# A change to a kernel

A Trainium2 kernel in raw Bass. Each change is traced through the code before it is run; then its result is given, and at the end why.

## The inputs

From the reference program:

~~~python
D_MODEL = 1024
BATCH = 1
SEQ = 256
DEPTH = 2
GRID_W = 64
CTX_LEN = 256
N_MOD = 9
D_FF = 2816
EPS = 1e-6
ROPE_BASE = 10000.0
RET_WIDTH = D_MODEL // 2
RET_HEADS = 4
RET_HEAD_DIM = RET_WIDTH // RET_HEADS
RET_CHUNK = 128
S5_WIDTH = D_MODEL - RET_WIDTH
S5_GROUP = 16
S5_GROUPS = S5_WIDTH // S5_GROUP
S5_STATE = 64
S5_DT_MIN = 0.001
S5_DT_MAX = 0.1
AB_IN_WIDTH = 4 * RET_WIDTH + S5_WIDTH
NA_HEADS = 16
NA_HEAD_DIM = D_MODEL // NA_HEADS
NA_KH_MAX = 8
NA_KW = 16
NA_QBLOCK_W = 16
NA_KSPAN_W = 2 * NA_KW
NEG_INF = -1e30
kernel_name = "hybrid_retention_s5_natten_macaron_dit"
~~~

The reference program's inputs, by name, type and shape:

~~~text
x: float32 [1, 256, 1024]
c: float32 [1, 1024]
ctx: float32 [1, 256, 1024]
c_ctx: float32 [1024]
w_mod: float32 [2, 1024, 9216]
b_mod: float32 [2, 9216]
norm_g: float32 [2, 3, 1024]
ffn_w1: float32 [2, 2, 1024, 5632]
ffn_w2: float32 [2, 2, 2816, 1024]
w_in_ab: float32 [1, 1024, 2560]
w_out_ab: float32 [1, 1024, 1024]
ret_decay_logit: float32 [1, 2, 4]
s5_lam_re: float32 [1, 2, 32, 64]
s5_lam_im: float32 [1, 2, 32, 64]
s5_log_dt: float32 [1, 2, 32]
s5_b_re: float32 [1, 2, 32, 64, 16]
s5_b_im: float32 [1, 2, 32, 64, 16]
s5_c_re: float32 [1, 2, 32, 16, 64]
s5_c_im: float32 [1, 2, 32, 16, 64]
s5_d: float32 [1, 512]
s5_glu_w: float32 [1, 512, 512]
s5_glu_b: float32 [1, 512]
na_w_qkv: float32 [1, 1024, 3072]
na_w_o: float32 [1, 1024, 1024]
na_rpb: float32 [1, 16, 15, 31]
final_g: float32 [1024]
~~~

## The kernel

This version passes the check below. Parts that the changes do not touch are left out, as marked.

~~~python
from contextlib import ExitStack
import numpy as np
import concourse.bass as bass
from concourse import mybir
F32 = mybir.dt.float32
F32R = mybir.dt.float32r
ALU = mybir.AluOpType
ACT = mybir.ActivationFunctionType
AX = mybir.AxisListType
P = 128
D = 1024
KT = D // P
NCTX = 256
NLAT = 256
T = NCTX + NLAT
# ... lines 16 to 19 left out
GRID_W = 64
NH = 16
# ... lines 22 to 35 left out
BASE, SIZE, ORDER = {}, {}, []
_n = 0
for _name, _count in SEGMENTS:
    BASE[_name], SIZE[_name] = _n, _count
# ... lines 40 to 57 left out
MAGIC = 1.5 * 2 ** 23
LN2_HI, LN2_LO = 0.693359375, -2.12194440e-4
TWO_PI = float(np.nextafter(np.float32(2 * np.pi), np.float32(0)))
# ... lines 61 to 63 left out
C_IDENT, C_SWAP, C_COS, C_SIN, C_STEP, C_WINDOW = 0, 128, 256, 512, 768, 896
C_END = 960
def shape_constants():
# ... lines 67 to 72 left out
    for p in range(P):
        pos = (t // GRID_W if p < 64 else t % GRID_W).astype(np.float32)
        ang = (pos * inv[p % 32]).astype(np.float32)
# ... lines 76 to 109 left out
    for n, segment in enumerate(("na_q", "na_k", "na_v")):
# ... lines 111 to 113 left out
def laid_out(x):
# ... lines 115 to 141 left out
    at = hd * RELH * RELW + (5 - p // GRID_W + r) * RELW - 48 + p % GRID_W + c
    rpb = x["na_rpb"].reshape(-1)
# ... lines 144 to 149 stand in the diff
        def sem(name):
            return ctx.enter_context(nc.semaphore(name))
        def sbuf(name, shape, dt=F32, scope=ctx):
            return scope.enter_context(nc.sbuf_tensor(name, shape, dt))
        const = sbuf("const", [P, C_END])
        ones = sbuf("ones", [P, P])
        eps = sbuf("eps", [P, 1])
        mean_c = sbuf("mean_c", [P, 1])
        warm = sbuf("warm", [P, 1])
# ... lines 159 to 170 left out
        half_pi = sbuf("half_pi", [P, 1])
        magic = sbuf("magic", [P, 1])
# ... lines 173 to 190 left out
        with ExitStack() as ffn:
# ... lines 192 to 195 left out
            with ExitStack() as mod:
                mod_raw = sbuf("mod_raw", [P, 2, 2, D], F32, mod)
                mod_junk = sbuf("mod_junk", [P, 2, D], mybir.dt.bfloat16, mod)
        with ExitStack() as start:
# ... lines 200 to 205 stand in the diff
            us = sbuf("us", [P, 16, P], F32, even)
            qk = sbuf("qk", [P, 8, T], F32, even)
            vtok = sbuf("vtok", [P, 4, 512], F32, even)
            sbuf("even_gap", [P, 512], F32, even)
            with ExitStack() as s5:
                tcos = sbuf("tcos", [P, 2, 4, P], F32, s5)
                tsin = sbuf("tsin", [P, 2, 4, P], F32, s5)
# ... lines 213 to 217 left out
                b_in = sbuf("b_in", [P, 2, 32, 16], F32, s5)
# ... lines 219 to 226 left out
                turns = sbuf("turns", [P, 32], F32, s5)
# ... lines 228 to 238 left out
        with ExitStack() as na:
# ... lines 240 to 246 left out
            bias = sbuf("bias", [P, NH, 6, GRID_W], F32, na)
# ... lines 248 to 252 left out
        pe_done = sem("pe_done")
        ps_free = [sem("ps_free0"), sem("ps_free1")]
        mod_in = [sem("mod_in0"), sem("mod_in1")]
        h_in = [sem(f"h_in{n}") for n in range(KT // 2)]
        start_in = [sem(f"start_in{n}") for n in range(KT)]
        start_even, start_hi, start_lo = sem("start_even"), sem("start_hi"), sem("start_lo")
        start_product, start_copied, start_turned = sem("start_product"), sem("start_copied"), sem("start_turned")
        start_gain = sem("start_gain")
        mod_summed, mod_ready = sem("mod_summed"), sem("mod_ready")
        sil_ready, g_split = sem("sil_ready"), sem("g_split")
        sq_ready, sq_summed = sem("sq_ready"), sem("sq_summed")
        total_ready, std_ready = sem("total_ready"), sem("std_ready")
        rstd_ready, rstd_spread = sem("rstd_ready"), sem("rstd_spread")
        scaled_ready, a_hi_ready = sem("scaled_ready"), sem("a_hi_ready")
        a_ready, gain_ready = sem("a_ready"), sem("gain_ready")
        half_done, h_half, sq_part, half_summed = sem("half_done"), sem("h_half"), sem("sq_part"), sem("half_summed")
        open_hi, open_lo = sem("open_hi"), sem("open_lo")
        g_hi_ready, normed_lat = sem("g_hi_ready"), sem("normed_lat")
        dve_chain = sem("dve_chain")
        final_ready = sem("final_ready")
        s5_sem = {n: sem("s5_" + n) for n in (
# ... lines 274 to 276 left out
        ret_sem = {n: sem("ret_" + n) for n in (
            "loads", "gam_in", "qk", "swapped", "rope", "gam", "exp1", "slope", "least", "cross", "exp2", "mask", "s", "p", "o",
            "osq", "kept", "gated", "sum", "std", "rstd", "spread", "mixed", "cast", "mix", "y_split", "ymix")}
        na_sem = {n: sem("na_" + n) for n in (
            "bias", "masked", "s", "added", "max", "exp", "recip", "scaled", "turned", "copied", "o",
            "hi", "mix")}
        out_stored = sem("out_stored")
        piece_in, piece_hi, piece_lo, piece_stored = sem("piece_in"), sem("piece_hi"), sem("piece_lo"), sem("piece_stored")
# ... lines 285 to 290 stand in the diff
        FFN_AT = [slice(t0, T) for t0 in FFN_T0[:3]] + [LAST_AT]
        NORM_T0 = (0, 0, 0, 0, 0, NCTX, NCTX)
        AFTER_NORM = ("ffn0.up0", "s5_in", "ffn1.up0", "ffn2.up0", "na_k", "ffn3.up0")
        def split_halves(segment, n):
            return n - BASE["ffn3.up0"] - 1 if segment.startswith("ffn3") else None
# ... lines 296 to 327 left out
        def last_h_tile(norm):
            return {1: "ffn0.down1", 2: "ab_out", 3: "ffn1.down1", 4: "ffn2.down1", 5: "na_out", 6: "ffn3.down1"}[norm]
# ... lines 330 to 336 left out
        prob = [scaled[:, 0], scaled[:, 1], normed[:, 0], normed[:, 1]]
# ... lines 338 to 343 stand in the diff
        out_at = [bank[0][:, (n % 4) * P:(n % 4) * P + P] for n in range(14)] + [ps_all[:, 0, 0:P], ps_sum[:, 0:P]]
# ... lines 345 to 375 left out
        def q_(name):
            return pt[:, STATE.index(name), :]
# ... lines 378 to 388 stand in the diff
                sp.wait_ge(pe_done, BASE["s5_in"])
                sp.wait_ge(s5_sem["b"], 2)
                sp.dma_start(skip[:].rearrange("p q c -> p (q c)"), i["s5_skip"]).then_inc(s5_sem["skip"], 16)
            if segment == "ffn1.up0":
                sp.wait_ge(ret_sem["ymix"], 4)
                sp.dma_start(cond[:].rearrange("p v c -> p (v c)"), i["cond"]).then_inc(cond_in, 16)
            if segment in BIAS_BESIDE:
                sp.wait_ge(pe_done, BASE["na_k"])
                n = 8 * BIAS_BESIDE.index(segment)
                sp.dma_start(bias[:, n:n + 8].rearrange("p h r c -> p (h r c)"), i["na_bias"][:, n * 384:(n + 8) * 384]
                             ).then_inc(na_sem["bias"], 16)
        @block.sync
        def _(sp):
# ... lines 402 to 424 left out
            def fetch_parts(j):
                sp.wait_ge(pe_done, BASE["ret_in"] + j - 1)
# ... lines 427 to 430 left out
            def retention_input():
                fetch_weights(BASE["ret_in"] + 1, 2048, 1)
                sp.wait_ge(piece_stored, 32 * PIECES)
                for j in range(2, 8):
                    fetch_parts(j)
                    if j <= 3:
# ... lines 437 to 442 stand in the diff
                    if segment == "glu" and slot == 0:
                        continue
                    if early(n, 1):
                        pass
                    elif not (last and slot):
                        fetch_weights(n + 1, width(segment), 1 - slot)
                    elif segment_of(BASE[segment] + SIZE[segment]):
                        fetch_weights(n + 1, width(segment_of(BASE[segment] + SIZE[segment])), 0)
                    fetch_mod(segment, it, slot)
                    p = piece_at(segment, it, slot)
                    if p is not None:
                        if not early(p, 1) and not (isinstance(p, int) and p == 8):
                            store_piece(p - 1)
                        load_piece(p)
                    elif segment == "ffn0.up0" and not early(it, 5) and slot == 0:
# ... lines 458 to 463 stand in the diff
            def load_mask(hd):
# ... lines 465 to 473 left out
            sp.dma_start(const[:, C_IDENT:C_IDENT + P], i["const"][:, C_IDENT:C_IDENT + P]).then_inc(ident_in, 16)
# ... lines 475 to 480 left out
                fetch_start(m)
# ... lines 482 to 489 stand in the diff
                    continue
                its = SIZE[segment] // 2
                body(segment, 0, its == 1)
                if segment == "ffn0.up0":
                    sp.wait_ge(mod_ready, FIRST_UNITS)
                if segment == "ffn0.down1":
                    sp.wait_ge(mod_ready, 32)
                    sp.dma_start(b_raw[:].rearrange("p n c k -> p (n c k)"), i["s5_b"]).then_inc(s5_sem["loads"], 16)
                    sp.dma_start(c_in[:].rearrange("p n c k -> p (n c k)"), i["s5_c"]).then_inc(s5_sem["loads"], 16)
                peeled = segment in ("ffn0.up0", "ffn0.up1")
                if peeled:
# ... lines 501 to 506 stand in the diff
                    body(segment, 2, False)
                    keep_mask(1)
                    body(segment, 3, True)
                    keep_mask(2)
                    keep_mask(3)
                    continue
                if segment == "glu":
                    sp.wait_ge(s5_sem["back"], 16)
                    sp.wait_ge(s5_sem["kmm"], 16)
# ... lines 516 to 522 stand in the diff
            for k in range(KT):
                sp.wait_ge(final_ready, k + 1)
# ... lines 525 to 527 left out
        def _(act):
            passed = [0]
            def split_hi(n, size, slot, count=1, half=None):
                act.wait_ge(w_in[slot], 8 * (n + 2 - slot) - passed[0])
                if not early(n, 2):
                    act.wait_ge(pe_done, n - 1)
                b = 0 if half is None else size // 2
                if half is not None:
                    nc.scalar.activation(w_hi[:, slot, 0:b], w_raw[:, slot, 0:b], ACT.Copy).then_inc(hi_half, 1)
                nc.scalar.activation(w_hi[:, slot, b:size], w_raw[:, slot, b:size], ACT.Copy).then_inc(hi_ready, count)
            def piece_to_high(p):
                if p is not None:
                    act.wait_ge(piece_in, 16 * (p + 1))
                    if early(p, 1):
                        act.wait_ge(a_ready, KT)
# ... lines 543 to 548 stand in the diff
                def finish(it, slot):
                    act.wait_ge(pe_done, BASE[segment] + 2 * it + slot + 1)
                    nc.scalar.activation(sil[:, slot, t0:T], ps[slot][:, 0, t0:T], ACT.Silu).then_inc(sil_ready, 1)
                    act.wait_ge(ps_free[slot], BASE[segment] // 2 + it + 1)
                    g = g_hi[:, bass.ds(2 * it + slot, 1), FFN_AT[int(segment[3])]].rearrange("p a t -> p (a t)")
                    nc.scalar.activation(g, gated[:, slot, t0:T], ACT.Copy).then_inc(g_hi_ready, 1)
                def body(it, last):
                    for slot in range(2):
# ... lines 557 to 562 stand in the diff
                    split_hi(BASE[segment] + 2, width(segment), 0, half=split_halves(segment, BASE[segment] + 2))
                    finish(0, 0)
                    finish(0, 1)
                    if segment in ("ffn0.up0", "ffn1.up0"):
                        act.wait_ge(cond_in, 16 if segment == "ffn0.up0" else 32)
                        nc.scalar.activation(cond[:], cond[:], ACT.Silu).then_inc(cond_ready, 1)
# ... lines 569 to 578 stand in the diff
                per = 1 if "down" in last_h_tile(k_norm) else 2
                if per == 1:
# ... lines 581 to 628 left out
            def halved_norm(k_norm):
# ... lines 630 to 640 left out
                def root(half):
                    act.wait_ge(total_ready, PART_BASE[k_norm] + half + 1)
                    nc.scalar.activation(std[:, 2 * half:2 * half + 2], total[:, 2 * half:2 * half + 2], ACT.Sqrt,
                                         bias=eps[:, 0:1]).then_inc(std_ready, 1)
                def high(k, half):
                    b, e = HALVES[half][1:]
                    act.wait_ge(scaled_ready, made(k_norm, k, half))
                    nc.scalar.activation(a_hi[:, k, b:e], ahead[k % 4][:, b:e], ACT.Identity,
                                         bias=modv[:, col(k_norm, 0) + k, half:half + 1]).then_inc(a_hi_ready, 1)
# ... lines 650 to 665 left out
            def norm(k_norm):
# ... lines 667 to 680 left out
                for k in range(KT):
                    act.wait_ge(scaled_ready, KT * PART_BASE[k_norm] + k + 1)
                    nc.scalar.activation(a_hi[:, k, LAST_AT], ahead[k % 4][:, NCTX:T], ACT.Identity,
                                         bias=modv[:, col(k_norm, 0) + k, 1:2]).then_inc(a_hi_ready, 1)
            def begin():
# ... lines 686 to 706 left out
                for k in range(KT):
                    act.wait_ge(scaled_ready, k + 1)
                    act.wait_ge(start_gain, k + 1)
                    for half, b, e in HALVES:
                        ins = nc.scalar.activation(a_hi[:, k, b:e], scaled[:, k % 2, b:e], ACT.Identity,
                                                   bias=modv[:, k, half:half + 1], scale=gain[:, half, k:k + 1])
# ... lines 713 to 715 left out
                    nc.scalar.activation(normed[:, k % 2, NCTX:T], scaled[:, k % 2, NCTX:T], ACT.Identity,
                                         bias=modv[:, k, 1:2], scale=gain[:, 1, k:k + 1]).then_inc(normed_lat, 1)
# ... lines 718 to 735 left out
            def exponentials(hd):
# ... lines 737 to 740 left out
                nc.scalar.activation(across, lag, ACT.Exp, bias=lg[5][:, 4 + hd:5 + hd],
                                     scale=lg[4][:, 4 + hd:5 + hd]).then_inc(R["cross"], 1)
                act.wait_ge(R["least"], hd + 1)
                nc.scalar.activation(mask_of[hd][:, 0, :], mask_of[hd][:, 0, :], ACT.Exp).then_inc(R["exp2"], 1)
            def prepare(t):
# ... lines 746 to 749 left out
                if t == 1:
# ... lines 751 to 753 left out
                    nc.scalar.activation(q_("shalf"), q_("u"), ACT.Sin, scale=TWO_PI / 2).then_inc(S["sin"], 1)
                if t == 2:
                    act.wait_ge(ret_sem["gam"], 1)
                    nc.scalar.activation(lg[1], lg[0], ACT.Exp, scale=-1.0).then_inc(ret_sem["exp1"], 1)
                if t == 3:
                    act.wait_ge(ret_sem["exp1"], 1)
                    nc.scalar.activation(lg[2], lg[1], ACT.Ln, bias=ones[:, 0:1]).then_inc(ret_sem["exp1"], 1)
            def mixer0():
                S, R = s5_sem, ret_sem
                base = BASE["ret_in"]
                norm(1)
                for j in range(2):
                    if j == 0:
                        split_hi(BASE["ret_in"], 2048, 0)
                    act.wait_ge(pe_done, BASE["s5_in"] + j + 1)
# ... lines 769 to 774 left out
                def evacuate(j):
                    n = base + j
                    act.wait_ge(pe_done, n + 1)
                    p = ps[j % 2]
                    if j < 4:
                        nc.scalar.activation(qk[:, 2 * j:2 * j + 2, :], p[:, :, :], ACT.Copy).then_inc(R["qk"], 1)
                    elif j < 6:
                        nc.scalar.activation(vtok[:, :, (j - 4) * 256:(j - 3) * 256],
# ... lines 783 to 797 stand in the diff
                        act.wait_ge(S["y"], 2 * b - 2)
                    for ri in range(2):
                        for g in range(2):
                            at = slice(64 * g, 64 * g + 64)
                            ins = nc.scalar.activation(cp[at, b % 2, :, ri, 0::9, 16 * g:16 * g + 16],
                                                       c_in[at, ri, 4 * b:4 * b + 4, :].rearrange("p (q d) k -> p q d k", d=2),
                                                       ACT.Copy, scale=1.0 if ri == 0 else -1.0)
                    ins.then_inc(S["present"], 1)
                def scan_rates(pair):
                    if pair >= 2:
                        act.wait_ge(S["scan"], pair - 1)
                    for d in range(2):
                        ins = nc.scalar.activation(rates[:, pair % 2, d, :, 1:P],
# ... lines 811 to 823 stand in the diff
                                         ACT.Copy).then_inc(S["vt"], 1)
                def kernel_rows(pair):
# ... lines 826 to 829 left out
                    for s in range(4):
                        at = 32 * (3 - s)
                        ins = nc.scalar.activation(kt[32 * s:32 * s + 32, b % 2, ql, :],
                                                   ps_sum[32 * ql:32 * ql + 32, at:at + P], ACT.Copy)
                    ins.then_inc(S["k"], 1)
                def gelu(pair):
                    m, q = pair // 4, pair % 4
                    act.wait_ge(S["y"], pair + 1)
                    for t in range(4):
# ... lines 839 to 851 stand in the diff
                def keep(hd):
                    act.wait_ge(R["o"], hd + 1)
                    nc.scalar.activation(hsq[hd], ps_sum[:], ACT.Square).then_inc(R["osq"], 1)
                    nc.scalar.activation(heads[:, hd, :], ps_sum[:], ACT.Copy).then_inc(R["kept"], 1)
                def sigmoids(j):
                    act.wait_ge(pe_done, BASE["glu"] + j + 1)
                    for m in range(2):
                        ins = nc.scalar.activation(sig[:, 2 * j + m, :], glu_to[j][m], ACT.Sigmoid,
                                                   bias=glu_b[:, 2 * j + m:2 * j + m + 1])
                    ins.then_inc(ps_free[j], 1)
                for b in range(8):
# ... lines 863 to 867 left out
                    if b >= 6:
# ... lines 869 to 875 stand in the diff
                    if b < 7:
                        scan_rates(2 * b + 2)
                    gelu(2 * b)
# ... lines 879 to 885 stand in the diff
                        evacuate(6)
                        evacuate(7)
                        kernel_rows(14)
                        kernel_rows(15)
# ... lines 890 to 892 left out
                nc.scalar.activation(warm[:], eps[:], ACT.Sigmoid)
# ... lines 894 to 900 left out
                nc.scalar.activation(hstd[:], bank[1][:, 0:16], ACT.Sqrt, bias=eps[:, 0:1], scale=D / P).then_inc(R["std"], 1)
                split_hi(BASE["ab_out"] + 1, 2048, 1)
                for hd in range(4):
                    act.wait_ge(R["mixed"], hd + 1)
                    nc.scalar.activation(a_hi[:, 4 + hd, :], heads[:, hd, :], ACT.Copy).then_inc(R["cast"], 1)
# ... lines 906 to 972 left out
        def _(dve):
# ... lines 974 to 978 left out
            def split_lo(n, size, slot, count=1, half=None):
# ... lines 980 to 985 left out
                nc.vector.tensor_tensor(w_lo[:, slot, b:size], w_raw[:, slot, b:size],
                                        w_hi[:, slot, b:size].bitcast(F32), ALU.subtract).then_inc(lo_ready, count)
            def piece_to_low(p):
                if p is not None:
# ... lines 990 to 992 left out
                    nc.vector.tensor_tensor(piece_low, piece_raw, piece_high.bitcast(F32), ALU.subtract).then_inc(piece_lo, 1)
            def mod_unit(u, raw, junk, acc, between=None):
# ... lines 995 to 1005 left out
                nc.vector.tensor_tensor(modv[:, at, :], mod_acc[:, acc],
                                        bias_mod[:, at].rearrange("p (m a) -> p m a", a=1).broadcast_to([P, 2, 2]),
                                        ALU.add).then_inc(mod_ready, 1)
            def mod_beside(segment, it, slot, between):
# ... lines 1010 to 1012 left out
                    return
# ... lines 1014 to 1019 stand in the diff
                def gating(it, slot):
# ... lines 1021 to 1023 left out
                def low(j, slot):
                    dve.wait_ge(g_hi_ready, g_base(segment) + j + 1)
                    hi, lo = [x[:, bass.ds(j, 1), FFN_AT[int(segment[3])]].rearrange("p a t -> p (a t)") for x in (g_hi, g_lo)]
                    nc.vector.tensor_tensor(lo, gated[:, slot, t0:T], hi.bitcast(F32), ALU.subtract).then_inc(g_split, 1)
                def body(it, last):
                    for slot in range(2):
                        nxt = width(segment) if not (last and slot) else width(segment_of(BASE[segment] + SIZE[segment]))
                        def between():
                            if not early(2 * it + slot, 1):
                                low(2 * it + slot - 1, 1 - slot)
# ... lines 1034 to 1039 stand in the diff
                    split_lo(BASE[segment] + 2, width(segment), 0, half=split_halves(segment, BASE[segment] + 2))
                    gating(0, 0)
                    low(0, 0)
                    gating(0, 1)
                else:
# ... lines 1045 to 1054 stand in the diff
                dve.wait_ge(pe_done, n + 1)
                for m in range(pair):
                    for half, b, e in halves(t0):
                        ins = nc.vector.scalar_tensor_tensor(
                            h[:, bass.ds(at + m, 1), b:e].rearrange("p a t -> p (a t)"),
                            ps[slot][:, m, b:e], gated_by[:, half, bass.ds(at + m, 1)],
                            h[:, bass.ds(at + m, 1), b:e].rearrange("p a t -> p (a t)"), ALU.mult, ALU.add)
                ins.then_inc(ps_free[slot], 1)
            def down(segment):
# ... lines 1064 to 1071 left out
                def body(it, last):
                    for slot in range(2):
                        n = BASE[segment] + 2 * it + slot
                        def between():
                            if not (last and slot):
                                split_lo(n + 1, width(segment), 1 - slot, half=split_halves(segment, n + 1))
                            elif nxt:
                                split_lo(n + 1, width(nxt), 1 - slot, half=split_halves(segment, n + 1))
                        mod_beside(segment, it, slot, between)
                        if segment == "ffn0.down0" and slot:
                            prepare(it)
                        if segment == "ffn0.down1":
                            t = 2 * it + slot
                            if 2 <= t < 6:
                                finished(t - 2)
                            if 1 <= t < 5:
                                least(t - 1)
                            if t in (0, 1, 3, 5):
                                prepare({0: 4, 1: 5, 3: 6, 5: 7}[t])
                        if not (last and slot and closing(segment)):
                            residual(n, slot, 2 * it + slot, 1, FFN_T0[f])
# ... lines 1093 to 1099 left out
            def halved_norm(k_norm):
# ... lines 1101 to 1119 left out
                def scale(k, half):
# ... lines 1121 to 1165 left out
            def norm(k_norm):
# ... lines 1167 to 1178 left out
                def scale(k):
# ... lines 1180 to 1197 left out
            def begin():
                def scale(k):
# ... lines 1200 to 1285 left out
            def prepare(tile):
                S = s5_sem
                mul, add, sub = ALU.mult, ALU.add, ALU.subtract
                def tt(o, a, b, op):
                    link(nc.vector.tensor_tensor(q_(o), q_(a), q_(b), op))
                def ts(o, a, s1, op1, s2=None, op2=ALU.bypass):
                    if s2 is None:
                        link(nc.vector.tensor_scalar(q_(o), q_(a), s1, None, op1))
                    else:
                        link(nc.vector.tensor_scalar(q_(o), q_(a), s1, s2, op1, op2))
                def nearest(o, a):
                    ts(o, a, MAGIC, ALU.add)
                    ts(o, o, MAGIC, ALU.subtract)
# ... lines 1299 to 1305 left out
                b4 = [bt[:, n, :].rearrange("p (c k) -> p c k", k=16) for n in range(4)]
# ... lines 1307 to 1319 left out
                if tile == 1:
# ... lines 1321 to 1330 left out
                    nc.vector.tensor_tensor(q_("u"), q_("u"), q_("x0"), sub).then_inc(S["act"], 1)
# ... lines 1332 to 1334 left out
                if tile == 2:
                    dve.wait_ge(S["tanh"], 2)
                    dve.wait_ge(S["sin"], 2)
                    ts("x1", "t", -1.0, mul, 1.0, add)
                    link(nc.vector.reciprocal(q_("x1"), q_("x1")))
                    tt("em1", "t", "x1", mul)
                    ts("em1", "em1", 2.0, mul)
                    ts("rad", "em1", 1.0, add)
                    tt("cm1", "shalf", "shalf", mul)
                    ts("cm1", "cm1", -2.0, mul)
                    ts("cos", "cm1", 1.0, add)
                    tt("nre", "em1", "cos", mul)
# ... lines 1347 to 1352 stand in the diff
                    tt("x0", "x0", "x1", add)
                    link(nc.vector.reciprocal(q_("x0"), q_("x0")))
                    tt("x1", "nre", "lre", mul)
                    tt("x2", "l1i", "lim", mul)
                    tt("x1", "x1", "x2", add)
                    tt("wre", "x1", "x0", mul)
# ... lines 1359 to 1373 left out
                    link(nc.vector.tensor_tensor(r4[:], q_("x0"), q_("x0"), mul))
# ... lines 1375 to 1385 left out
                if tile == 6:
                    dve.wait_ge(S["loads"], 32)
                    w2 = [q_(x).rearrange("p (c a) -> p c a", a=1).broadcast_to([P, 32, 16]) for x in ("wre", "wim")]
                    nc.vector.tensor_tensor(b4[0], b_raw[:, 0], w2[0], mul)
                    nc.vector.tensor_tensor(b4[1], b_raw[:, 1], w2[1], mul)
# ... lines 1391 to 1401 stand in the diff
                base = BASE["ret_in"]
# ... lines 1403 to 1405 left out
                for j in range(2):
                    dve.wait_ge(pe_done, BASE["s5_in"] + j + 1)
# ... lines 1408 to 1453 left out
                def c_combine(b, g):
# ... lines 1455 to 1459 left out
                    for ri, op in ((0, add), (1, sub)):
                        o = [part[2 * ri + n][at].rearrange("p (q n k) -> p q n k", q=2, n=8) for n in range(2)]
# ... lines 1462 to 1477 stand in the diff
                        products(b + 1, 0, 2)
                    dve.wait_ge(S["rot"], pair + 1)
                    nc.vector.tensor_tensor(rot[:, 0, :, 0, :], rot[:, 0, :, 0, :], rot[:, 1, :, 0, :], add)
                    nc.vector.tensor_tensor(rot[:, 0, :, 1, :], rot[:, 0, :, 1, :], rot[:, 1, :, 1, :], sub).then_inc(S["z"], 1)
# ... lines 1482 to 1487 left out
                    nc.vector.tensor_tensor_scan(sq_acc[:], rates[:, slot].rearrange("p d r j -> p (d r j)"), scaled[:, 0],
                                                 0.0, mul, add).then_inc(S["scan"], 1)
# ... lines 1490 to 1495 left out
                    nc.vector.tensor_tensor(back[:, 1], zs[:, :, ::-1, :], table(tsin, pair), mul).then_inc(S["back"], 1)
# ... lines 1497 to 1504 left out
                def rope(j):
                    for m in range(2):
# ... lines 1507 to 1509 left out
                        nc.vector.tensor_tensor(p, p, const[:, C_SIN:C_SIN + NLAT], mul)
                        link(nc.vector.tensor_tensor(x, x, const[:, C_COS:C_COS + NLAT], mul))
                        nc.vector.tensor_tensor(x, x, p, add).then_inc(R["rope"] if m == 0 else ps_free[j % 2], 1)
                dve.wait_ge(S["pads"], 1)
# ... lines 1514 to 1528 stand in the diff
                    if b < 4:
                        rope(b)
# ... lines 1531 to 1544 left out
                def y_mix(j):
                    dve.wait_ge(ps_free[j], (BASE["glu"] + j) // 2 + 1)
                    for m in (2 * j, 2 * j + 1):
                        link(nc.vector.tensor_tensor(y[:, m, :], y[:, m, :], sig[:, m, :], mul))
                        link(nc.vector.tensor_copy(a_hi[:, m, :], y[:, m, :]))
                        nc.vector.tensor_tensor(a_lo[:, m, :], y[:, m, :], a_hi[:, m, :].bitcast(F32), sub).then_inc(R["ymix"], 1)
                dve.wait_ge(S["gelu"], 12)
                dve.wait_ge(pe_done, BASE["glu"])
# ... lines 1553 to 1705 left out
        def _(pe):
# ... lines 1707 to 1714 left out
            def up(segment):
                t0 = FFN_T0[int(segment[3])]
                def body(it):
                    for slot in range(2):
                        pe.wait_ge(lo_ready, BASE[segment] + 2 * it + slot + 1)
                        pe.wait_ge(ps_free[slot], BASE[segment] // 2 + it)
                        w = [x[:, slot].rearrange("p (k h f) -> p k h f", k=KT, h=2) for x in (w_hi, w_lo)]
                        for k in range(KT):
                            for m in range(2):
                                mm = three(ps[slot][:, m, t0:T], [x[:, k, m] for x in w],
                                           (a_hi[:, k, FFN_AT[int(segment[3])]], a_lo[:, k, FFN_AT[int(segment[3])]]),
                                           k == 0, k == KT - 1)
                        mm.then_inc(pe_done, 1)
                opens = segment in AFTER_NORM
# ... lines 1729 to 1734 left out
            def down(segment):
# ... lines 1736 to 1749 left out
                its = SIZE[segment] // 2
# ... lines 1751 to 2256 left out
~~~

## The check

Each version is built for the chip and then run in the instruction-level simulator with its race detector on. The run must end, and the outputs must be finite and agree with the reference within bounds. A version can fail by a data race, a semaphore race, a deadlock, NaN or inf, wrong values, a read of memory that it has not written, or a refusal by the build. The simulator fills memory that was never written with NaN and refuses most reads of bytes that still belong to an earlier tile.

## Change 1, to the kernel above

~~~diff
--- before.py
+++ after.py
@@ -144,6 +144,7 @@
     out["na_bias"] = rpb[np.clip(at, 0, rpb.size - 1)].reshape(P, NH * 6 * GRID_W)
     return {n: np.ascontiguousarray(a) for n, a in out.items()}
 def program(nc, i, out):
+    turned_by = nc.dram_tensor("turned_by", (8, P, 1024), F32, kind="Internal").ap()
     masks = nc.dram_tensor("masks", (4, P, 1024), F32, kind="Internal").ap()
     parts = nc.dram_tensor("parts", (PIECES, 2, P, 1024), F32, kind="Internal").ap()
     with ExitStack() as ctx:
@@ -200,6 +201,11 @@
             start_w = sbuf("start_w", [P, KT, KT, 2 * P], F32, start)
             start_row = sbuf("start_row", [P, 2, 2 * P], F32, start)
             cond_pad = sbuf("cond_pad", [P, KT, 32], F32, start)
+        with ExitStack() as beside_up1:
+            sbuf("early_gap0", [P, 10, T], F32, beside_up1)
+            early_table = [sbuf("early_table0", [P, 2, T], F32, beside_up1)]
+            sbuf("early_gap1", [P, 10, T], F32, beside_up1)
+            early_table.append(sbuf("early_table1", [P, 2, T], F32, beside_up1))
         with ExitStack() as end:
             out_t = sbuf("out_t", [P, KT, NLAT], F32, end)
         with ExitStack() as even:
@@ -285,6 +291,8 @@
         parts_in = [sem("parts_in0"), sem("parts_in1")]
         mask_kept = [sem(f"mask_kept{n}") for n in range(4)]
         mask_in = [sem(f"mask_in{n}") for n in range(4)]
+        turn_ready, table_kept = sem("turn_ready"), sem("table_kept")
+        table_in = [sem("table_in0"), sem("table_in1")]
         NORM_OF = (0, 2, 3, 5)
         FFN_T0 = (0, 0, 0, NCTX)
         LAST_AT = slice(112, 112 + NLAT)
@@ -338,6 +346,7 @@
         decay_of = [sq[:]] + [decay[:, n] for n in range(3)]
         lag, across = normed[:, 0, :], normed[:, 1, :]
         mask_of = [sil, gated, scaled, sil]
+        early_sin, early_cos = [x[:, 0, :] for x in early_table], [x[:, 1, :] for x in early_table]
         ahead = [scaled[:, 0], scaled[:, 1], normed[:, 0], normed[:, 1]]
         hsq = [sq[:, 0], sq[:, 1], normed[:, 0], normed[:, 1]]
         spread_to = [bank[2], bank[0], bank[3], bank[1]]
@@ -378,11 +387,12 @@
         def table(x, pair):
             b, ql = pair // 2, pair % 2
             return x[:, b % 2, 2 * ql:2 * ql + 2, :].rearrange("p d (a j) -> p d a j", a=1).broadcast_to([P, 2, 2, P])
-        def mixer_loads(sp, segment):
+        def mixer_loads(sp, segment, store_tables):
             if segment == "ffn0.down0":
                 sp.dma_start(pt[:, 0:3, :].rearrange("p a c -> p (a c)"), i["s5_rows"]).then_inc(s5_sem["rows"], 16)
                 sp.dma_start(lgam, i["decay"]).then_inc(ret_sem["gam_in"], 16)
             if segment == "ffn0.down1":
+                store_tables(7)
                 sp.wait_ge(piece_stored, 32 * PIECES)
                 sp.dma_start(lag, i["lags"]).then_inc(ret_sem["loads"], 16)
             if segment == "ret_in":
@@ -437,6 +447,7 @@
                         sp.wait_ge(lo_ready, BASE["ret_in"] + j - 1)
                         sp.dma_start(w_raw[:, j - 2, 0:width("glu")], i["tiles"][BASE["glu"] + j - 2, :, 0:width("glu")]
                                      ).then_inc(w_in[j - 2], 16)
+                    load_tables(j)
             def body(segment, it, last):
                 for slot in range(2):
                     n = BASE[segment] + 2 * it + slot
@@ -458,6 +469,19 @@
                         store_piece(7)
                     elif segment == "ffn0.up1" and early(it, 3) and slot == 0:
                         store_piece(PIECES - 1)
+                    if segment == "ffn0.up1" and 2 * it + slot >= 3:
+                        store_tables(2 * it + slot - 3)
+            def store_tables(b):
+                sp.wait_ge(s5_sem["tables"], b + 1)
+                sp.dma_start(turned_by[b, :, 0:512], early_sin[b % 2]).then_inc(table_kept, 16)
+                sp.dma_start(turned_by[b, :, 512:1024], early_cos[b % 2]).then_inc(table_kept, 16)
+            def load_tables(b):
+                if b >= 2:
+                    sp.wait_ge(s5_sem["x"], 2 * b - 2)
+                else:
+                    sp.wait_ge(table_kept, 32 * 8)
+                sp.dma_start(tsin[:, b % 2].rearrange("p c j -> p (c j)"), turned_by[b, :, 0:512]).then_inc(table_in[b % 2], 16)
+                sp.dma_start(tcos[:, b % 2].rearrange("p c j -> p (c j)"), turned_by[b, :, 512:1024]).then_inc(table_in[b % 2], 16)
             def keep_mask(hd):
                 sp.wait_ge(ret_sem["mask"], hd + 1)
                 sp.dma_start(masks[hd], mask_of[hd][:].rearrange("p n t -> p (n t)")).then_inc(mask_kept[hd], 16)
@@ -482,8 +506,10 @@
             sp.dma_start(const[:, P:C_END], i["const"][:, P:C_END]).then_inc(const_in, 16)
             sp.dma_start(cond[:].rearrange("p v c -> p (v c)"), i["cond"]).then_inc(cond_in, 16)
             for segment in ORDER:
-                mixer_loads(sp, segment)
+                mixer_loads(sp, segment, store_tables)
                 if segment == "ret_in":
+                    load_tables(0)
+                    load_tables(1)
                     retention_input()
                     sp.wait_ge(s5_sem["v"], 16)
                     load_mask(0)
@@ -501,6 +527,9 @@
                     body(segment, 1, False)
                 if segment == "ffn0.up1":
                     body(segment, 2, False)
+                    body(segment, 3, False)
+                    body(segment, 4, True)
+                    continue
                 if segment == "ffn0.down1":
                     body(segment, 1, False)
                     keep_mask(0)
@@ -516,7 +545,7 @@
                     for hd in range(1, 4):
                         load_mask(hd)
                 if its > 2:
-                    with sp.Fori(3 if segment == "ffn0.up1" else 2 if peeled else 1, its - 1) as it:
+                    with sp.Fori(2 if peeled else 1, its - 1) as it:
                         body(segment, it, False)
                 if its > 1:
                     body(segment, its - 1, True)
@@ -543,6 +572,28 @@
                     else:
                         act.wait_ge(piece_stored, 32 * p)
                     nc.scalar.activation(piece_high, piece_raw, ACT.Copy).then_inc(piece_hi, 1)
+            def angles(b):
+                S = s5_sem
+                if b == 0:
+                    act.wait_ge(turn_ready, 1)
+                    act.wait_ge(pe_done, BASE["ffn0.up1"])
+                if b >= 2:
+                    act.wait_ge(table_kept, 32 * (b - 1))
+                for c in range(4):
+                    ins = nc.scalar.activation(early_sin[b % 2][:, P * c:P * c + P], const[:, C_STEP:C_STEP + P],
+                                               ACT.Copy, scale=turns[:, 4 * b + c:4 * b + c + 1])
+                ins.then_inc(S["ang"], 1)
+                act.wait_ge(S["ang"], b + 1)
+                nc.scalar.activation(early_cos[b % 2], early_sin[b % 2], ACT.Identity, bias=magic[:, 0:1]).then_inc(S["magic"], 1)
+            def sines(b):
+                S = s5_sem
+                act.wait_ge(S["frac"], b + 1)
+                nc.scalar.activation(early_cos[b % 2], early_sin[b % 2], ACT.Abs).then_inc(S["abs"], 1)
+                act.wait_ge(S["abs"], b + 1)
+                nc.scalar.activation(early_sin[b % 2], early_sin[b % 2], ACT.Sin, scale=-TWO_PI)
+                nc.scalar.activation(early_cos[b % 2], early_cos[b % 2], ACT.Sin, bias=half_pi[:, 0:1],
+                                     scale=-TWO_PI).then_inc(S["tables"], 1)
+                nc.scalar.activation(warm[:], eps[:], ACT.Silu)
             def up(segment):
                 t0 = FFN_T0[int(segment[3])]
                 opens = segment in AFTER_NORM
@@ -557,6 +608,11 @@
                         nxt = width(segment) if not (last and slot) else width(segment_of(BASE[segment] + SIZE[segment]))
                         split_hi(BASE[segment] + 2 * it + slot + 1, nxt, 1 - slot,
                                  half=split_halves(segment, BASE[segment] + 2 * it + slot + 1))
+                        if segment == "ffn0.up1":
+                            if 2 <= 2 * it + slot:
+                                sines(2 * it + slot - 2)
+                            if 1 <= 2 * it + slot < 9:
+                                angles(2 * it + slot - 1)
                         finish(it, slot)
                         piece_to_high(piece_at(segment, it, slot))
                 if opens:
@@ -569,10 +625,11 @@
                 if segment == "ffn0.up0":
                     body(1, False)
                 if segment == "ffn0.up1":
-                    body(0, False)
-                    body(1, False)
-                with act.Fori(2 if segment in ("ffn0.up0", "ffn0.up1") else 1 if opens else 0, SIZE[segment] // 2 - 1) as it:
-                    body(it, False)
+                    for it in range(SIZE[segment] // 2 - 1):
+                        body(it, False)
+                else:
+                    with act.Fori(2 if segment == "ffn0.up0" else 1 if opens else 0, SIZE[segment] // 2 - 1) as it:
+                        body(it, False)
                 body(SIZE[segment] // 2 - 1, True)
             def square(k_norm, k, slot):
                 t0 = NORM_T0[k_norm]
@@ -783,15 +840,6 @@
                                              p.rearrange("p a (b c) -> p (a b) c", b=2), ACT.Copy).then_inc(ps_free[j % 2], 1)
                     else:
                         nc.scalar.activation(gs[:, 2 * j - 12:2 * j - 10, :], p[:, :, :], ACT.Silu).then_inc(ps_free[j % 2], 1)
-                def angles(b):
-                    if b >= 2:
-                        act.wait_ge(S["x"], 2 * b - 2)
-                    for c in range(4):
-                        ins = nc.scalar.activation(tsin[:, b % 2, c, :], const[:, C_STEP:C_STEP + P],
-                                                   ACT.Copy, scale=turns[:, 4 * b + c:4 * b + c + 1])
-                    ins.then_inc(S["ang"], 1)
-                    act.wait_ge(S["ang"], b + 1)
-                    nc.scalar.activation(tcos[:, b % 2], tsin[:, b % 2], ACT.Identity, bias=magic[:, 0:1]).then_inc(S["magic"], 1)
                 def present_outputs(b):
                     act.wait_ge(S["pads"], 1)
                     if b >= 2:
@@ -811,13 +859,6 @@
                                                    ones[:, 1:P].rearrange("p (a j) -> p a j", a=1).broadcast_to([P, 2, P - 1]), ACT.Copy,
                                                    scale=r4[:, 2 * pair + d:2 * pair + d + 1])
                     ins.then_inc(S["rates"], 1)
-                def sines(b):
-                    act.wait_ge(S["frac"], b + 1)
-                    nc.scalar.activation(tcos[:, b % 2], tsin[:, b % 2], ACT.Abs).then_inc(S["abs"], 1)
-                    act.wait_ge(S["abs"], b + 1)
-                    nc.scalar.activation(tsin[:, b % 2], tsin[:, b % 2], ACT.Sin, scale=-TWO_PI)
-                    nc.scalar.activation(tcos[:, b % 2], tcos[:, b % 2], ACT.Sin, bias=half_pi[:, 0:1],
-                                         scale=-TWO_PI).then_inc(S["tables"], 1)
                 def turned(pair):
                     act.wait_ge(S["turned"], pair + 1)
                     nc.scalar.activation(vt[:, pair % 2].rearrange("p a b -> p (a b)"), bank[1 + pair % 2][:],
@@ -839,13 +880,11 @@
                         ins = nc.scalar.activation(y[32 * q:32 * q + 32, m, t::4],
                                                    out_at[pair][32 * t:32 * t + 32, :], ACT.Gelu_apprx_tanh)
                     ins.then_inc(S["gelu"], 1)
-                angles(0)
                 present_outputs(0)
                 act.wait_ge(mask_kept[1], 16)
                 scan_rates(0)
                 scan_rates(1)
                 split_hi(base + 1, 2048, 1)
-                sines(0)
                 evacuate(0)
                 turned(0)
                 turned(1)
@@ -869,7 +908,6 @@
                         passed[0] = 48
                         split_hi(base + b + 2, width("glu"), b % 2, 7 if b == 6 else 1)
                     if b < 7:
-                        angles(b + 1)
                         present_outputs(b + 1)
                         turned(2 * b + 2)
                         turned(2 * b + 3)
@@ -879,7 +917,6 @@
                     if b < 5:
                         evacuate(b + 1)
                     if b < 7:
-                        sines(b + 1)
                         scan_rates(2 * b + 3)
                     if b == 6:
                         act.wait_ge(S["c"], 8)
@@ -1014,6 +1051,10 @@
                 begin = MOD_BESIDE[segment][2]
                 dve.wait_ge(mod_in[slot], 16 * (MOD_LOADS[segment][slot] + it + 1 - begin))
                 mod_unit(u, mod_raw[:, slot], mod_junk, slot, between)
+            def fraction(b):
+                dve.wait_ge(s5_sem["magic"], b + 1)
+                nc.vector.scalar_tensor_tensor(early_sin[b % 2], early_cos[b % 2], MAGIC, early_sin[b % 2], ALU.subtract,
+                                               ALU.subtract).then_inc(s5_sem["frac"], 1)
             def up(segment):
                 t0 = FFN_T0[int(segment[3])]
                 opens = segment in AFTER_NORM
@@ -1034,6 +1075,8 @@
                             split_lo(BASE[segment] + 2 * it + slot + 1, nxt, 1 - slot,
                                      half=split_halves(segment, BASE[segment] + 2 * it + slot + 1))
                         mod_beside(segment, it, slot, between)
+                        if segment == "ffn0.up1" and 1 <= 2 * it + slot < 9:
+                            fraction(2 * it + slot - 1)
                         gating(it, slot)
                         piece_to_low(piece_at(segment, it, slot))
                 if opens:
@@ -1045,10 +1088,14 @@
                     body(0, False)
                 if segment in ("ffn0.up0", "ffn1.up0"):
                     dve.wait_ge(cond_ready, 2 if segment == "ffn0.up0" else 3)
-                if segment in ("ffn0.up0", "ffn0.up1"):
+                if segment == "ffn0.up0":
                     body(1, False)
-                with dve.Fori(2 if segment in ("ffn0.up0", "ffn0.up1") else 1, SIZE[segment] // 2 - 1) as it:
-                    body(it, False)
+                if segment == "ffn0.up1":
+                    for it in range(1, SIZE[segment] // 2 - 1):
+                        body(it, False)
+                else:
+                    with dve.Fori(2 if segment == "ffn0.up0" else 1, SIZE[segment] // 2 - 1) as it:
+                        body(it, False)
                 body(SIZE[segment] // 2 - 1, True)
                 low(SIZE[segment] - 1, 1)
             def residual(n, slot, at, pair, t0, gated_by=gate):
@@ -1347,6 +1394,9 @@
                     tt("nre", "nre", "cm1", add)
                     tt("l1i", "rad", "sin", mul)
                     tt("l1r", "rad", "cos", mul)
+                    ts("u", "u", 4.0, mul)
+                    nearest("x0", "u")
+                    nc.vector.tensor_tensor(turns[:], q_("u"), q_("x0"), sub).then_inc(turn_ready, 1)
                 if tile == 3:
                     tt("x0", "lre", "lre", mul)
                     tt("x1", "lim", "lim", mul)
@@ -1391,11 +1441,8 @@
                     nc.vector.tensor_tensor(b4[2], b_raw[:, 0], w2[1], mul)
                     link(nc.vector.tensor_tensor(b4[3], b_raw[:, 1], w2[0], mul))
                 if tile == 7:
-                    ts("u", "u", 4.0, mul)
-                    nearest("x0", "u")
-                    nc.vector.tensor_tensor(turns[:], q_("u"), q_("x0"), sub).then_inc(S["b"], 1)
                     nc.vector.tensor_tensor(b_in[:, 0], b4[0], b4[1], sub)
-                    nc.vector.tensor_tensor(b_in[:, 1], b4[2], b4[3], add).then_inc(S["b"], 1)
+                    nc.vector.tensor_tensor(b_in[:, 1], b4[2], b4[3], add).then_inc(S["b"], 2)
             def mixer0():
                 S, R = s5_sem, ret_sem
                 mul, add, sub = ALU.mult, ALU.add, ALU.subtract
@@ -1462,16 +1509,12 @@
                         ins = nc.vector.tensor_tensor(cp[at, b % 2, :, ri, 1:9, 16 * g:16 * g + 16], o[0], o[1], op)
                     if g == 1:
                         ins.then_inc(S["c"], 1)
-                def fraction(b):
-                    dve.wait_ge(S["magic"], b + 1)
-                    nc.vector.scalar_tensor_tensor(tsin[:, b % 2], tcos[:, b % 2], MAGIC, tsin[:, b % 2], sub,
-                                                   sub).then_inc(S["frac"], 1)
                 def pair_of_states(pair):
                     b, slot = pair // 2, pair % 2
                     products, combine = (c_products, c_combine) if slot else (w_products, w_combine)
                     v = bank[1 + slot][:].rearrange("p (d r j) -> p d r j", d=2, r=2)
                     dve.wait_ge(S["v"], pair + 1)
-                    dve.wait_ge(S["tables"], b + 1)
+                    dve.wait_ge(table_in[b % 2], 32 * (b // 2 + 1))
                     nc.vector.tensor_tensor(rot[:, 0], v, table(tcos, pair), mul)
                     nc.vector.tensor_tensor(rot[:, 1], v[:, :, ::-1, :], table(tsin, pair), mul).then_inc(S["rot"], 1)
                     if b < 7:
@@ -1514,15 +1557,12 @@
                 w_products(0, 0, 4)
                 w_combine(0, 0)
                 w_combine(0, 1)
-                fraction(0)
                 c_products(0, 0, 4)
                 c_combine(0, 0)
                 c_combine(0, 1)
                 split_lo(base + 1, 2048, 1)
                 for b in range(8):
                     pair_of_states(2 * b)
-                    if b < 7:
-                        fraction(b + 1)
                     if b == 6:
                         split_lo(base + 8, width("glu"), 0, 7)
                     pair_of_states(2 * b + 1)
~~~

### Trace

1. The hunks, in order.
- Adds DRAM `turned_by` (8, P, 1024).
- Adds scope `beside_up1`: gap of 10 T-wide tiles, a 2-tile table, a gap of 10, a 2-tile table.
- Adds semaphores `turn_ready`, `table_kept`, `table_in[0..1]`, and views `early_sin`, `early_cos`.
- `mixer_loads` takes `store_tables` and calls `store_tables(7)` at `ffn0.down1`.
- `retention_input` calls `load_tables(j)` for j 2..7; `load_tables(0)` and `(1)` precede it.
- The SP body in `ffn0.up1` calls `store_tables(2*it+slot-3)` from unit 3; that segment is unrolled to five trips on SP, ACT and DVE.
- ACT `angles`, `sines` move from `mixer0` into `up`; DVE `fraction` likewise.
- `turns` is computed in `prepare(2)`, not `prepare(7)`; `S["b"]` gets one increment of 2.
- `pair_of_states` waits on `table_in` instead of `S["tables"]`.

2. Unrolling. SP ends with `body(segment, 4, True)`, so `ffn0.up1` has 10 units, j = 0..9. ACT runs `range(4)` then trip 4; DVE runs body 0, `range(1, 4)`, then trip 4. All make j = 0..9. The remaining Fori starts at 2 for `ffn0.up0`, as before.

3. Where do the early tables lie? `g_hi[:, bass.ds(2 * it + slot, 1), ...]` uses tile indices 0..9 in this segment. The gaps skip exactly ten 2 KiB tiles, then take two, twice over. That fits two 12-tile arrays at the base of the `ffn` scope, which closes before `beside_up1` opens. The declaration of `g_hi` is left out, so this is the layout that the sizes suggest. The previous readers of tiles 10 and 11 would be the matmuls of `ffn0.down0`; `angles(0)` has `act.wait_ge(pe_done, BASE["ffn0.up1"])`, which covers them.

4. `turns`. `prepare(2)` begins with `dve.wait_ge(S["sin"], 2)`, so ACT has finished reading `u` (`shalf` from `u`). `u` is then scaled, rounded through `x0`, and subtracted into `turns` with `turn_ready`. `x0` is rewritten by the first line of tile 3. `angles(0)` waits for `turn_ready` 1. Whether hidden lines of tiles 3 to 6 read `u` is not printed, nor is the placement of `turns`.
`S["b"]` still reaches 2, on the last DVE write in order, and SP's wait for 2 is met.

5. ACT and DVE handshakes.
- j=1: ACT `angles(0)`: `ang` 1, `magic` 1. DVE `fraction(0)`: waits `magic` 1, sets `frac` 1.
- j=2: ACT `sines(0)`: waits `frac` 1, sets `tables` 1; `angles(1)` sets `magic` 2; DVE `fraction(1)`.
- j=3: `sines(1)` sets `tables` 2; `angles(2)` waits `table_kept` 32, then rewrites table 0.
- j=8: `sines(6)`, `angles(7)`, `fraction(7)`.
- j=9: `sines(7)`, no angles.
Does DVE hang behind ACT? `fraction(j-1)` needs only ACT work placed before `finish`, and `gating` follows it, so no cycle arises. Operands are fp32 in SBUF, and the VectorE instruction's two tensor inputs both start at partition 0.

6. SP against ACT for a deadlock: `angles(2)` at j=3 needs store 0, which SP issues at its j=3 after `tables` 1. SP's j=3 fetch reuses slot 0, filled by unit base+2, whose high split ACT made at j=1. A piece store there waits on earlier splits. No cycle is visible.

7. `table_kept` by hand. `store_tables(b)`:
`sp.wait_ge(s5_sem["tables"], b + 1)`, then two `dma_start(...).then_inc(table_kept, 16)`. All eight stores use this one semaphore. The readers are `act.wait_ge(table_kept, 32 * (b - 1))` for b = 2..7, and the wait for 256 in `load_tables`.
For b=2 the wait is 32, meant as "store 0 has landed". Can store 1 be in flight at that wait? Store 1 needs `tables` 2. `sines(1)` raises that at ACT's j=3, immediately before `angles(2)` reaches the wait for 32. So store 1's issue is not behind the wait.

8. Does something on SP hold store 1 until store 0 has landed? SP runs store 0 at its j=3 and store 1 at its j=4. Between them stand the j=4 `fetch_weights`, `fetch_mod` and piece transfers. `table_kept` is a new semaphore, and its only waits are the two in the diff; SP has none until `load_tables`. Weights for j=4 go to slot 1, whose previous content base+3 is split at ACT's j=2, earlier than `sines(1)`. So nothing printed makes SP see store 0's completion first.

9. Is the order of the queue enough? The Trainium skill's page "DMA: Bandwidth & Descriptors" says that completion is not FIFO per issuing engine, and that two DMAs in flight sharing a semaphore can meet a wait early, because the later one's per-engine increments fill the count. Here four DMAs of 16 can be in flight, and 32 can be made from parts of stores 0 and 1.

10. The consequence: `angles(2)` writes `early_sin[0]` by `ACT.Copy` while a part of store 0 may still be reading it. A write-after-read hazard thus sits behind the ambiguous wait. Middle trip, b=4: the wait is 96 for stores 0..2; store 3 needs `tables` 4, from `sines(3)` at j=5, just before `angles(4)` at j=5. Same shape. Last, b=7: wait 192 against store 6, released by `sines(6)` at j=8 before `angles(7)`. All six waits share the fault.

11. Compare `piece_stored`, which is also cumulative: ACT waits `32 * p` and then makes the high part of piece p. `store_piece(p)` must carry that high part, so its increments come after the wait. `table_kept` lacks this, since store b-1's release precedes the wait for b.

12. `table_in`. Slot 0 gets 32 for b=0 and another 32 for b=2. The b=2 load waits `S["x"]` 2, which is what the removed `angles` waited for before overwriting the same slot. DVE's `pair_of_states(0)` and `(1)` wait for 32 before producing that progress. Wait values 32, 64, 96, 128 match two loads per visit. No ambiguity.

13. Aliasing of the final `tsin`, `tcos` with FFN buffers: the `ret_in` loads are preceded on SP by `sp.wait_ge(pe_done, BASE["s5_in"])`, so `ffn0.down1` is finished. `load_tables(0)` waits for 256, a total over all 16 stores, which is unambiguous and makes `turned_by` written before it is read.

14. Progress in `retention_input`: `load_tables(2)` waits `x` 2 before `fetch_parts(3)`; `evacuate(3)` is not due until b=2, after both pairs of b=0. `load_tables(6)` waits `x` 10 before part 7, due at b=6. No hang found.

15. Weighing. The handshakes, counts and the reload are sound as printed. The certain fault is the six ACT waits on `table_kept`, unordered with the increments of the following store whatever the schedule. The write into the early table behind it is the resulting hazard, met after the wait itself. The forecast is a semaphore race at the first such wait, `angles(2)`; a data race report on the early table is the nearest alternative.

Verdict before the run: it fails with a semaphore race (chance of passing: 12 in 100).

### Result

The version failed with a semaphore race.

~~~text
SemaphoreRace: Activation (I-1323) waits for semaphore $247 table_kept >= 64, which can be met by SP (I-280) (incremented it to 48), SP (I-281) (incremented it to 64) and also by SP (I-287) (incremented it to 80), SP (I-288) (incremented it to 96): on hardware the wait may pass after either.
~~~

## Trying a fix

Step 10 found it. ACT's wait for 64 is `angles(3)`, counting SP's stores 0 and 1 (48 and 64 are store 1's); 80 and 96 are store 2's, ordered neither after store 1 nor after that wait. Let SP see `table_kept` reach `32 * b` before store `b`, mending these waits without another semaphore.

~~~diff
--- before.py
+++ after.py
@@ -474,4 +474,6 @@
             def store_tables(b):
                 sp.wait_ge(s5_sem["tables"], b + 1)
+                if b:
+                    sp.wait_ge(table_kept, 32 * b)
                 sp.dma_start(turned_by[b, :, 0:512], early_sin[b % 2]).then_inc(table_kept, 16)
                 sp.dma_start(turned_by[b, :, 512:1024], early_cos[b % 2]).then_inc(table_kept, 16)
~~~

Store `b` is issued only after all `32 * b` increments of earlier stores, so its own cannot help to meet ACT's wait for `32 * (b - 1)` or any smaller one. SP's new wait needs only stores already issued, so it closes no cycle, and the total stays 256. The remaining risk is a data race that the first message hid, likely over the bytes of `early_table1` in left-out declarations. Chance of passing: 74 in 100.

The patched version failed with a data race.

~~~text
RaceCondition: Single-core race (core 0)
WRITE(gs) without proper synchronization with prior op READ(c_in) which is Activation instruction #464, but this WRITE is only synchronized with Activation instructions through #463.
Prior Instruction I-1842 : ACT Activation wait:S[s5_y]>=12 out=[dt.float32@cp_set+1280:[[2560, 64], [640, 2], [288, 2], [1, 16]]] in=[dt.float32@c_in_set+448:[[1024, 64], [1, 64]], 0, 1, 0] func=ActivationFunctionType.Copy 
Current Instruction I-1863 : ACT Activation wait:S[pe_done]>=47 out=[dt.float32@gs_set:[[2048, 128], [1, 1024]]] in=[dt.float32@ps_all_set:[[2048, 128], [1, 1024]], 0, 1, 0] func=ActivationFunctionType.Silu  update:S[ps_free0]++1
~~~

### A second try, on top of the first

The semaphore race is gone; another fault that it hid now shows. I-1842 waits `S["y"]` 12, that is `2 * b - 2` for b = 7: `present_outputs(7)`, reading `c_in` from element 448 = 28 * 16. I-1863 is the Silu of `evacuate(6)`, writing `gs` over those bytes. Both run on ACT, but program order alone does not count; ACT is synchronised only through #463. Before the change, `sines(7)` ran between them, and its wait for `S["abs"]` 8, raised by a later ACT instruction, also showed the reads finished. Removing `sines(b + 1)` from the loop removed that. `S["c"]` 8 is DVE's progress and evidently does not cover these reads. ACT can wait for its own `S["present"]` 8.

~~~diff
--- before.py
+++ after.py
@@ -922,4 +922,5 @@
                         scan_rates(2 * b + 3)
                     if b == 6:
+                        act.wait_ge(S["present"], 8)
                         act.wait_ge(S["c"], 8)
                         evacuate(6)
~~~

`present_outputs(0)` and the seven calls at b = 0..6 raise `S["present"]` to 8, the last raise sitting on the final of the four reads. All precede `evacuate(6)` on ACT, so the wait is always met and covers every read of `c_in`. It adds no cycle and no semaphore. What remains is another ordering that the removed `S["ang"]` or `S["abs"]` waits gave later ACT work, likely in left-out lines. Chance of passing: 80 in 100.

The patched version passed the check.

The runs bear out both patches: the SP wait removed the first report, and the `S["present"]` wait, run only with it, removed the second (not run on a chip). The patch cures both faults. It gives up overlap between stores of the two different tables, which separate counters would have kept. The first try's doubt about `early_table1` was a guess at left-out declarations, and the run reported `gs` over `c_in` instead. The first try argues about the wait for `32 * (b - 1)`, but the wait that store `b` could help to meet is that of `angles(b + 1)` for `32 * b`; the SP wait covers it too, since all `32 * b` counted increments come before store `b`. The second try's "every read of `c_in`" is shown for the reads of `present_outputs` on ACT only; any reads by DVE are in left-out lines.

## Why change 1 failed

The deciding hazard is in the Trainium skill's DMA page, which step 9 names. By the check's rule, an increment that a `>=` wait does not count is harmless if it is ordered after that wait or after the increments that the wait counted; store 2's increments had neither order. Before the change no such store existed: ACT made the tables directly in `tsin` and `tcos`, and `S["x"]` guarded their reuse. By that page a chip could be harmed too: ACT could overwrite a table that store 1 still reads (not run).

The second fault has its own rule: the check wants a compute instruction's read shown complete before a later write of the same bytes, even on one engine, and a wait on a semaphore raised by the reading instruction, or by a later compute instruction of that engine, supplies it. Deleting a computation can delete such a wait. For this fault only the check is shown to object: whether a chip could let the later write pass the read on ACT's in-order queue was not tried.

The trace in hindsight. Steps 7 to 9 decided it: a shared count, with the next store released before the wait. The cause is right, but the first place is not.

Step 15, "at the first such wait, `angles(2)`", is false: the reported 64 is 32 × 2, so `angles(3)`; `angles(2)` waits for 32.

Step 10's "All six waits share the fault" is not borne out for b = 2, and neither are step 7's "store 1's issue is not behind the wait" and step 9's "32 can be made from parts of stores 0 and 1", which speak of the same pair. The same holds for step 10's first example, `angles(2)` writing while store 0 is read, and for step 15's "six ACT waits" that are unordered "whatever the schedule". Step 8 likely missed `store_piece(PIECES - 1)`, printed under `early(it, 3) and slot == 0`, which at unit 4 may hold store 1 behind ACT's piece work after `angles(2)`; its waits are left out.

Step 3's layout and the doubts on `u` rested on left-out lines; the patched version passed, so the check found no fault there and no hang.

No step asks what the ACT waits that left `mixer0` with `angles` and `sines` had ordered for the lines that stay. The second run shows the cost: the race on `gs` and `c_in` was in the change from the start, hidden by the first report.

To carry over. When DMAs share one cumulative semaphore, check for each wait that every increment it does not count is ordered after the wait or after the increments that it counts. Test each trip separately, because other waits on the issuing queue may protect some trips. When a change moves work away, list what its waits had ordered for the lines that stay.
